# A change to a kernel

A Trainium2 kernel in Tile. Each change is traced through the code before it is run; then its result is given, and at the end why.

## The inputs

From the reference program:

~~~python
D_MODEL = 1024
BATCH = 1
SEQ = 1024
DEPTH = 2
CTX_LEN = 256
GRID_W = 64
MIX_W = D_MODEL
FOURIER_W = MIX_W // 4
FOURIER_GROUPS = 4
FOURIER_GD = FOURIER_W // FOURIER_GROUPS
POOL_W = MIX_W // 4
POOL_WINDOWS = (2, 4, 8, 16)
POOL_GD = POOL_W // len(POOL_WINDOWS)
ATTN_W = MIX_W - FOURIER_W - POOL_W
QK_DIM = 64
V_DIM = 2 * QK_DIM
N_HEADS = ATTN_W // V_DIM
QK_W = N_HEADS * 2 * QK_DIM
Q_BLOCK = 128
ROPE_THETA = 10000.0
EPS = 1e-6
A_OFF = 0
B_OFF = A_OFF + FOURIER_W
Q_OFF = B_OFF + POOL_W
K_OFF = Q_OFF + QK_W
V_OFF = K_OFF + QK_W
G_OFF = V_OFF + ATTN_W
IN_W = G_OFF + MIX_W
kernel_name = "hybrid_fourier_pool_diffattn_dit"
_drawn_inputs = setup_inputs
def setup_inputs(seed: int = 0) -> dict:
    key = jax.random.key(seed)
    ks = jax.random.split(key, 16)
    f32 = jnp.float32
    nrm = lambda k, shape: jax.random.normal(k, shape, dtype=f32)
    return {
        'x': nrm(ks[0], (BATCH, SEQ, D_MODEL)),
        'c': nrm(ks[1], (BATCH, D_MODEL)),
        'ctx': nrm(ks[2], (BATCH, CTX_LEN, D_MODEL)),
        'c_ctx': nrm(ks[3], (D_MODEL,)),
        'norm_g': 1.0 + 0.02 * nrm(ks[4], (DEPTH, D_MODEL)),
        'w_mod': nrm(ks[5], (DEPTH, D_MODEL, 3 * D_MODEL)) * D_MODEL ** -0.5,
        'b_mod': 0.02 * nrm(ks[6], (DEPTH, 3 * D_MODEL)),
        'w_in': nrm(ks[7], (DEPTH, D_MODEL, IN_W)) * D_MODEL ** -0.5,
        'w_fourier': nrm(ks[8], (DEPTH, FOURIER_GROUPS, FOURIER_GD, FOURIER_GD)) * FOURIER_GD ** -0.5,
        'w_pool': nrm(ks[9], (DEPTH, len(POOL_WINDOWS), POOL_GD, POOL_GD)) * POOL_GD ** -0.5,
        'pool_scale': 1.0 + 0.1 * nrm(ks[10], (DEPTH, POOL_W)),
        'qk_norm_g': 1.0 + 0.02 * nrm(ks[11], (DEPTH, 2, QK_DIM)),
        'lam_vecs': 0.1 * nrm(ks[12], (DEPTH, 4, QK_DIM)),
        'subln_g': 1.0 + 0.02 * nrm(ks[13], (DEPTH, V_DIM)),
        'w_out': nrm(ks[14], (DEPTH, MIX_W, D_MODEL)) * MIX_W ** -0.5,
    }
def setup_inputs(seed=0):
    import zlib
    import numpy as np
    out = dict(_drawn_inputs(seed))
    spreads = {}
    factors = {'norm_g': 4.325, 'qk_norm_g': 8.0, 'lam_vecs': 5.691, 'subln_g': 8.0}
    for name, (base, spread) in spreads.items():
        noise = np.random.default_rng([zlib.crc32(name.encode()), seed]).standard_normal(out[name].shape)
        drawn = base * np.exp(spread * noise) if base else spread * noise
        out[name] = jnp.asarray(drawn.astype(out[name].dtype))
    for name, factor in factors.items():
        out[name] = (out[name] * factor).astype(out[name].dtype)
    return out
~~~

## The kernel

This version passes the check below. Parts that the changes do not touch are left out, as marked.

~~~python
import math
import numpy as np
import concourse.bass as bass
import concourse.bacc as bacc
import concourse.tile as tile
from concourse import mybir
from concourse.bass_utils import run_bass_kernel_spmd
F32 = mybir.dt.float32
F32R = mybir.dt.float32r
AF = mybir.ActivationFunctionType
ALU = mybir.AluOpType
AX = mybir.AxisListType
PSUM = bass.MemoryType.PSUM
DRAM = bass.MemoryType.DRAM
D = 1024
SEQ = 1024
CTX = 256
NTOK = SEQ + CTX
KT = D // 128
NH = 4
EPS = 1e-6
MULT, ADD, SUB = ALU.mult, ALU.add, ALU.subtract
GATE_F, IN_A, GATE_P, IN_B, GATE_T0, GATE_T1, IN_K0, IN_K1, IN_Q0, IN_Q1, IN_V0, IN_V1 = range(12)
CHUNK_COL = [2048, 0, 2304, 256, 2560, 2816, 1024, 1280, 512, 768, 1536, 1792]
def build(tc, I, out):
    nc = tc.nc
    pe, act, dve, pool, sp = nc.tensor, nc.scalar, nc.vector, nc.gpsimd, nc.sync
    cpool = tc.alloc_tile_pool(name="const", bufs=1)
    big = tc.alloc_tile_pool(name="big", bufs=28)
    wp = tc.alloc_tile_pool(name="w", bufs=2)
    e2p = tc.alloc_tile_pool(name="e2", bufs=9)
    smp = tc.alloc_tile_pool(name="sm", bufs=12)
    PSP = {}
    drp = tc.alloc_tile_pool(name="dr", bufs=1, space=DRAM)
    cnt = [0]
    def nm(s):
        cnt[0] += 1
        return f"{s}_{cnt[0]}"
    def T5(shape, dt=F32):
        return big.tile(shape, dt, tag="t5", name=nm("t5"))
    def E2(shape=(128, 512), dt=F32):
        return e2p.tile(list(shape), dt, tag="e2", name=nm("e2"))
    def SM(n=1, dt=F32):
        return smp.tile([128, n], dt, tag=f"sm{n}", name=nm("sm"), bufs={1: 16, 4: 14}.get(n, 4))
    def ps_phase(which):
        if PSP:
            PSP["pool"].release()
        PSP["pool"] = tc.alloc_tile_pool(name=nm("ps"), bufs=8 if which == "A" else 2, space=PSUM, reuse_waits="tile")
    def PS(dt=F32):
        return PSP["pool"].tile([128, 1536], dt, tag="S", name=nm("S"))
    def PX(dt=F32, n=512):
        return PSP["pool"].tile([128, n], dt, tag="x", name=nm("x"))
    def C(shape, name, dt=F32):
        return cpool.tile(shape, dt, name=name)
    def const(name, shape, key=None):
        t = C(shape, name)
        act.dma_start(t, I[key or name])
        return t
    cT = C([128, KT, 2], "cT")
    sp.dma_start(cT, I["cT"])
    ones = C([128, 128], "ones")
    dve.memset(ones, 1.0)
    mhalf = C([128, 8], "mhalf")
    dve.memset(mhalf, -0.5)
    sc = C([128, KT, 2], "sc")
    th = SM(16)
    act.activation(th[:, 0:1], ones[:, 0:1], AF.Tanh)
    act.activation(th, cT.rearrange("p k t -> p (k t)"), AF.Tanh, scale=0.5)
    dve.scalar_tensor_tensor(sc.rearrange("p k t -> p (k t)"), th, 1.0, cT.rearrange("p k t -> p (k t)"), ADD, MULT)
    dve.tensor_scalar(sc, sc, 0.5, None, MULT)
    ident = const("ident", [128, 128])
    ngT = const("ngT", [128, 2, KT])
    bmodT = const("bmodT", [128, 2, 16])
    poolw = const("poolw", [128, 2])
    pooledge = const("pooledge", [128, 2, 16])
    pscT = const("pscT", [128, 2, 2])
    identR = C([128, 128], "identR", F32R)
    shiftT = [C([128, KT, 2], f"shiftT{l}") for l in range(2)]
    scaleT = [C([128, KT, 2], f"scaleT{l}") for l in range(2)]
    lamneg = [C([128, 1], f"lamneg{l}") for l in range(2)]
    sublnR = [C([128, 128], f"subln{l}") for l in range(2)]
    xpart = [drp.tile([10, 128, D], F32, name=f"xpart{l}") for l in range(2)]
    x1 = drp.tile([10, 128, D], F32, name="x1")
    qd = [drp.tile([10, 128, 512], F32, name=f"qd{l}") for l in range(2)]
    r1 = C([128, 10], "r1")
    gsd = [drp.tile([10, 128, 512], F32, name=f"gsd{l}") for l in range(2)]
    growd = [[drp.tile([128, D], F32, name=f"growd{l}_{t}") for t in range(2)] for l in range(2)]
    def lam_setup(l):
        lam_init = 0.8 - 0.6 * math.exp(-0.3 * l)
        lv = E2([128, 4, 64])
        act.dma_start(lv.rearrange("p a b -> p (a b)"), I["lam"][l:l + 1].partition_broadcast(128)[:, 0, :])
        pr = E2([128, 2, 64])
        dve.tensor_tensor(pr, lv[:, 0:4:2, :], lv[:, 1:4:2, :], MULT)
        s2 = SM(2)
        dve.tensor_reduce(s2, pr, AX.X, ADD)
        act.activation(s2, s2, AF.Exp)
        t = SM(1)
        dve.tensor_tensor(t, s2[:, 1:2], s2[:, 0:1], SUB)
        dve.tensor_scalar(lamneg[l], t, -lam_init, None, ADD)
        sg = E2([128, 128])
        act.dma_start(sg, I["subln"][l:l + 1].partition_broadcast(128)[:, 0, :])
        dve.tensor_scalar(sublnR[l], sg, 0.5 * (1.0 - lam_init), None, MULT)
    def mod_finish(l, k, sh, scl):
        n = sh.shape[1]
        def cols(t, o):
            return t[:, l, o + k:o + k + n].unsqueeze(2).to_broadcast([128, n, 2])
        dve.tensor_tensor(shiftT[l][:, k:k + n, :], sh, cols(bmodT, 0), ADD)
        t = SM(16)
        tv = t.rearrange("p (k t) -> p k t", t=2)[:, 0:n, :]
        dve.tensor_tensor(tv, scl, cols(bmodT, 8), ADD)
        dve.tensor_scalar(tv, tv, 1.0, None, ADD)
        dve.tensor_tensor(scaleT[l][:, k:k + n, :], tv, cols(ngT, 0), MULT)
    def mod0_load(q):
        ws = []
        for kp in range(KT // 2):
            w = T5([128, 2, 512])
            sp.dma_start(w, I["wmS"][q, 2 * kp:2 * kp + 2].rearrange("k p c -> p k c"))
            ws.append(w)
        return ws
    def mod0_mm(ws, half_way=None):
        ps = PX()
        for k in range(KT):
            if k == KT // 2 and half_way:
                half_way()
            pe.matmul(ps[0:2, :], lhsT=sc[:, k, :], rhs=ws[k // 2][:, k % 2, :], start=(k == 0), stop=(k == KT - 1))
        return ps
    def mod0_fin(q, pm):
        row = E2()
        dve.tensor_copy(row[0:2, :], pm[0:2, :])
        ps = PX()
        psv = ps[:, 0:8].rearrange("p (i c t) -> p i c t", i=2, c=2)
        for i in range(4):
            pe.transpose(ps[:, 2 * i:2 * i + 2], row[0:2, i * 128:i * 128 + 128], ident[0:2, 0:2])
        mod_finish(0, 2 * q, psv[:, 0], psv[:, 1])
    def mod0_acc(ws, acc):
        for k in range(KT):
            for i in range(2):
                w = ws[k // 2][:, k % 2, i * 256:i * 256 + 256]
                for t in range(2):
                    a, sk = acc[:, 2 * i + t, :], sc[:, k, t:t + 1]
                    if k == 0:
                        dve.tensor_scalar(a, w, sk, None, MULT)
                    else:
                        dve.scalar_tensor_tensor(a, w, sk, a, MULT, ADD)
            yield
    def mod0_sum(q, acc):
        ps = PX()
        psv = ps[:, 0:8].rearrange("p (i c t) -> p i c t", i=2, c=2)
        for i in range(2):
            for ct in range(2):
                for t in range(2):
                    pe.matmul(psv[:, i, ct, t:t + 1], lhsT=acc[:, 2 * i + t, ct * 128:ct * 128 + 128],
                              rhs=ones[:, 0:1], start=True, stop=True)
        mod_finish(0, 2 * q, psv[:, 0], psv[:, 1])
    def mod_acc(src, c0, sides, res, eng2=None):
        acc = T5([128, 2, 512])
        res.append(acc)
        ws = []
        def load(kp):
            w = T5([128, 2, 512])
            act.dma_start(w, src[2 * kp:2 * kp + 2, :, c0:c0 + 512].rearrange("k p c -> p k c"))
            ws.append(w)
        load(0)
        load(1)
        yield
        for k in range(KT):
            for s in sides:
                a, w, sk = acc[:, s, :], ws[k // 2][:, k % 2, :], sc[:, k, s:s + 1]
                if k == 0:
                    dve.tensor_scalar(a, w, sk, None, MULT)
                else:
                    dve.scalar_tensor_tensor(a, w, sk, a, MULT, ADD)
            if k % 2 and k // 2 + 2 < KT // 2:
                load(k // 2 + 2)
            yield
    def gate_rows(l, src, c0, sides):
        for hf in range(2):
            accs = []
            yield from mod_acc(src, c0 + hf * 512, sides, accs)
            for s in sides:
                bm = E2()
                sp.dma_start(bm, I["bmodg"][l:l + 1, hf * 512:hf * 512 + 512].partition_broadcast(128)[:, 0, :])
                yield
                yield
                ps = PX()
                pe.matmul(ps, lhsT=ones, rhs=accs[0][:, s, :], start=True, stop=True)
                dve.tensor_tensor(bm, ps, bm, ADD)
                sp.dma_start(growd[l][s][:, hf * 512:hf * 512 + 512], bm)
    def mod1():
        m1 = C([128, 2, KT, 2], "m1")
        m1v = m1.rearrange("p a k t -> p (a k) t")
        def total(q, acc):
            ps = PX()
            psv = ps[:, 0:8].rearrange("p (c t) -> p c t", t=2)
            for ct in range(4):
                for s in range(2):
                    pe.matmul(psv[:, ct, s:s + 1], lhsT=acc[:, s, ct * 128:ct * 128 + 128],
                              rhs=ones[:, 0:1], start=True, stop=True)
            dve.tensor_copy(m1v[:, 4 * q:4 * q + 4, :], psv)
        last = None
        for q in range(4):
            accs = []
            for n, _ in enumerate(mod_acc(I["wmB"], q * 512, (0, 1), accs)):
                if n == 4 and last is not None:
                    total(q - 1, last)
                yield
            last = accs[0]
        for _ in range(3):
            yield
        total(3, last)
        mod_finish(1, 0, m1[:, 0], m1[:, 1])
    def x_load(src, j):
        x = T5([128, D])
        sp.dma_start(x, src[j])
        return x
    def x_rms(x, r):
        ss = SM(2)
        for hf in range(2):
            if hf:
                yield
            sq = E2()
            act.activation(sq, x[:, hf * 512:hf * 512 + 512], AF.Square, accum_out=ss[:, hf:hf + 1])
        pool.tensor_tensor(r, ss[:, 0:1], ss[:, 1:2], ADD)
        pool.tensor_scalar(r, r, 1.0 / D, EPS, MULT, ADD)
        pool.tensor_tensor(r, r, mhalf[:, 0:1], ALU.pow)
    GROUPS = {0: (0, 1, 2, 3), 1: (4, 5, 6, 7), 2: (8, 9)}
    def h_block(l, k, g, xn, H, on_act=False):
        tiles = GROUPS[g]
        s = 1 if g == 2 else 0
        n = 128 * len(tiles)
        c0 = tiles[0] * 128
        ps = PX()
        for i, j in enumerate(tiles):
            pe.transpose(ps[:, i * 128:i * 128 + 128], xn[j][:, k * 128:k * 128 + 128], ident)
        hf = E2()
        sc1, sh1 = scaleT[l][:, k, s:s + 1], shiftT[l][:, k, s:s + 1]
        if on_act:
            act.activation(hf[:, :n], ps[:, :n], AF.Identity, scale=sc1, bias=sh1)
        else:
            dve.tensor_scalar(hf[:, :n], ps[:, :n], sc1, sh1, MULT, ADD)
        act.activation(H[k][0][:, c0:c0 + n], hf[:, :n], AF.Copy)
        eng = dve if g == 2 else pool
        eng.tensor_tensor(H[k][1][:, c0:c0 + n], hf[:, :n], H[k][0][:, c0:c0 + n].bitcast(F32), SUB)
    wsrc = []
    for l in range(2):
# ... lines 246 to 250 left out
    def w_dma():
        if wsrc:
            src, a, b = wsrc.pop(0)
            sts = []
            for hf in range(2):
                st = wp.tile([128, a // 2, b], F32, tag="st", name=nm("st"), bufs=2)
                sp.dma_start(st, src[:, hf * (a // 2):(hf + 1) * (a // 2), :])
                sts.append(st)
            wst.append((sts, a, b))
    def w_pieces(lo_eng):
        sts, a, b = wst.pop(0)
        hi = wp.tile([128, a, b], F32R, tag="wh", name=nm("wh"))
        lo = wp.tile([128, a, b], F32R, tag="wl", name=nm("wl"))
        wready.append((hi, lo))
        for hf, st in enumerate(sts):
            sl = slice(hf * (a // 2), (hf + 1) * (a // 2))
            act.activation(hi[:, sl, :], st, AF.Copy)
            lo_eng[hf].tensor_tensor(lo[:, sl, :], st, hi[:, sl, :].bitcast(F32), SUB)
            yield
    def w_split(lo_eng=(dve, pool)):
        if wst:
            for _ in w_pieces(lo_eng):
                pass
    def w_get(*lo_eng):
        w_split(*lo_eng)
        w_dma()
        return wready.pop(0)
    def cols(ntok):
        return [(c0, min(512, ntok - c0)) for c0 in range(0, ntok, 512)]
    def proj_T_k(ps, H, W, ct, ntok, k, only=None):
        n = 3 * k
        for wi, hi in ((0, 0), (0, 1), (1, 0)):
            for p, (c0, m) in zip(ps, cols(ntok)):
                if only is None or c0 // 512 in only:
                    pe.matmul(p[:, :m], lhsT=W[wi][:, k, ct * 128:ct * 128 + 128],
                              rhs=H[k][hi][:, c0:c0 + m], start=(n == 0), stop=(n == 3 * KT - 1))
            n += 1
    def proj_T(H, W, ct, ntok, *parts):
        ps = [PX() for _ in cols(ntok)]
        for part in parts or (None,):
            for k in range(KT):
                proj_T_k(ps, H, W, ct, ntok, k, part)
        return ps
    def proj_tok(H, W, npair, post):
        for p in range(npair):
            bank = PX()
            for i in range(2):
                j = 2 * p + i
                n = 0
                for k in range(KT):
                    for hi, wi in ((0, 0), (0, 1), (1, 0)):
                        pe.matmul(bank[:, i * 256:i * 256 + 256], lhsT=H[k][hi][:, j * 128:j * 128 + 128],
                                  rhs=W[wi][:, k, :], start=(n == 0), stop=(n == 3 * KT - 1))
                        n += 1
            post(p, bank)
    def fourier_tabs(l):
        tabs = [E2([128, 4, 128]) for _ in range(5)]
        for i in range(4):
            sp.dma_start(tabs[i], I["dft"][:, i])
        sp.dma_start(tabs[4], I["dftc"])
        return tabs
    def fourier_load(l, ct):
        cs = E2([128, 4, 128])
        sp.dma_start(cs[:, 0:2, :], I["cd"])
        sp.dma_start(cs[:, 2, :], I["wfb"][l, ct])
        return cs
    def fourier_mix(cs):
        M, Ml = [T5([128, 2, 256], F32R) for _ in range(2)]
        ps = PX()
        for i in range(2):
            pe.matmul(ps[:, i * 128:i * 128 + 128], lhsT=cs[:, i, :], rhs=cs[:, 2, :], start=True, stop=True)
        act.activation(M[:, 1, 0:128], ps[:, 128:256], AF.Copy)
        act.activation(M[:, 1, 128:256], ps[:, 0:128], AF.Copy)
        act.activation(M[:, 0, 0:128], ps[:, 0:128], AF.Copy)
        act.activation(M[:, 0, 128:256], ps[:, 128:256], AF.Copy, scale=-1.0)
        dve.tensor_tensor(Ml[:, 1, 0:128], ps[:, 128:256], M[:, 1, 0:128].bitcast(F32), SUB)
        dve.tensor_tensor(Ml[:, 1, 128:256], ps[:, 0:128], M[:, 1, 128:256].bitcast(F32), SUB)
        pool.tensor_copy(Ml[:, 0, 0:128], Ml[:, 1, 128:256].bitcast(F32))
        pool.tensor_scalar(Ml[:, 0, 128:256], Ml[:, 1, 0:128].bitcast(F32), -1.0, 0.0, MULT, ADD)
        return M, Ml
    def fourier_fft(A, ntok):
        RT = math.sqrt(0.5)
        F = T5([128, 10, 128])
        s = E2()
        d = E2([128, 4, 128])
        dve.tensor_tensor(s, A[:, 0:512], A[:, 512:1024], ADD)
        pool.tensor_tensor(d.rearrange("p a b -> p (a b)"), A[:, 0:512], A[:, 512:1024], SUB)
        e = E2([128, 4, 128])
        ev = e.rearrange("p a b -> p (a b)")
        dve.tensor_tensor(ev[:, 0:256], s[:, 0:256], s[:, 256:512], ADD)
        dve.tensor_tensor(F[:, 4:6, :].rearrange("p a b -> p (a b)"), s[:, 0:256], s[:, 256:512], SUB)
        dve.tensor_tensor(F[:, 0, :], e[:, 0, :], e[:, 1, :], ADD)
        dve.tensor_tensor(F[:, 1, :], e[:, 0, :], e[:, 1, :], SUB)
        pool.tensor_tensor(e[:, 2, :], d[:, 1, :], d[:, 3, :], SUB)
        pool.tensor_tensor(e[:, 3, :], d[:, 1, :], d[:, 3, :], ADD)
        dve.scalar_tensor_tensor(F[:, 2, :], e[:, 2, :], RT, d[:, 0, :], MULT, ADD)
        dve.scalar_tensor_tensor(F[:, 6, :], e[:, 2, :], -RT, d[:, 0, :], MULT, ADD)
        dve.scalar_tensor_tensor(F[:, 3, :], e[:, 3, :], -RT, d[:, 2, :], MULT, SUB)
        dve.scalar_tensor_tensor(F[:, 7, :], e[:, 3, :], -RT, d[:, 2, :], MULT, ADD)
        if ntok > SEQ:
            dve.tensor_tensor(F[:, 8, :], A[:, 1024:1152], A[:, 1152:1280], ADD)
            dve.tensor_tensor(F[:, 9, :], A[:, 1024:1152], A[:, 1152:1280], SUB)
        n = ntok // 128
        hi, lo = [T5([128, 10, 128], F32R) for _ in range(2)]
        act.activation(hi[:, :n, :], F[:, :n, :], AF.Copy)
        pool.tensor_tensor(lo[:, :n, :], F[:, :n, :], hi[:, :n, :].bitcast(F32), SUB)
        return hi, lo
    def fourier_chan(F, M, ntok):
        U = [T5([128, 4, 256]) for _ in range(2)]
        def pair(z0, m0, z1, m1):
            ps = PX()
            for i, z, m in ((0, z0, m0), (1, z1, m1)):
                for n, (f, w) in enumerate(((0, 0), (0, 1), (1, 0))):
                    pe.matmul(ps[:, i * 256:i * 256 + 256], lhsT=F[f][:, z, :], rhs=M[w][:, m, :], start=(n == 0), stop=(n == 2))
            return ps[:, 0:256], ps[:, 256:512]
        a, b = pair(0, 0, 1, 0)
        act.activation(U[0][:, 0, :], a, AF.Copy)
        act.activation(U[1][:, 0, :], b, AF.Copy)
        for k in (1, 2, 3):
            a, b = pair(2 * k, 0, 2 * k + 1, 1)
            c = E2([128, 256])
            act.activation(c, b, AF.Copy)
            hi, lo = U[0][:, k, :], U[1][:, 4 - k, :]
            if k == 2:
                hi, lo = lo, hi
            dve.tensor_tensor(hi, a, c, ADD)
            dve.tensor_tensor(lo, a, c, SUB)
        if ntok > SEQ:
            V = T5([128, 2, 256])
            a, b = pair(8, 0, 9, 0)
            act.activation(V[:, 0, :], a, AF.Copy)
            act.activation(V[:, 1, :], b, AF.Copy)
            U.append(V)
        return U
    def fourier_tok(Us, tabs, gs, ntok):
        zf = T5([128, NTOK])
        def part2(half, U):
            py = PX()
            for i in range(4 if half < 2 else 2):
                if half < 2:
                    co, si = tabs[half][:, i, :], tabs[2 + half][:, i, :]
                else:
                    co, si = tabs[4][:, i, :], tabs[4][:, 2 + i, :]
                pe.matmul(py[:, i * 128:i * 128 + 128], lhsT=U[:, i, 0:128], rhs=co, start=True, stop=False)
                pe.matmul(py[:, i * 128:i * 128 + 128], lhsT=U[:, i, 128:256], rhs=si, start=False, stop=True)
            if half < 2:
                def v(t):
                    return t[:, 0:SEQ].rearrange("p (b a) -> p a b", a=8)[:, half * 4:half * 4 + 4, :]
                yv = py.rearrange("p (a b) -> p a b", a=4)
            else:
                def v(t):
                    return t[:, SEQ:NTOK].rearrange("p (b a) -> p a b", a=2)
                yv = py[:, 0:256].rearrange("p (a b) -> p a b", a=2)
            dve.tensor_tensor(v(zf), yv, v(gs), MULT)
        for half, U in enumerate(Us):
            part2(half, U)
        hi = T5([128, NTOK], F32R)
        lo = T5([128, NTOK], F32R)
        act.activation(hi[:, :ntok], zf[:, :ntok], AF.Copy)
        pool.tensor_tensor(lo[:, :ntok], zf[:, :ntok], hi[:, :ntok].bitcast(F32), SUB)
        return hi, lo
    def pooling(l, ct, wpb, gs, b, ntok):
        psc = pscT[:, l, ct:ct + 1]
        zs = []
        for c0, L in ((0, SEQ), (SEQ, CTX)):
            if c0 >= ntok:
                continue
            Lp = L + 16
            new = T5 if c0 == 0 else E2
            u = new([128, Lp])
            dve.memset(u[:, 0:8], 0.0)
            dve.memset(u[:, 8 + L:Lp], 0.0)
            for q0 in range(0, L, 512):
                m = min(512, L - q0)
                ps = PX()
                pe.matmul(ps[:, :m], lhsT=wpb, rhs=b[:, c0 + q0:c0 + q0 + m], start=True, stop=True)
                act.activation(u[:, 8 + q0:8 + q0 + m], ps[:, :m], AF.Copy, scale=psc)
            s2 = new([128, Lp])
            s4 = new([128, Lp])
            dve.tensor_tensor(s2[:, 1:Lp], u[:, 0:Lp - 1], u[:, 1:Lp], ADD)
            if ct == 0:
                pool.tensor_tensor(s4[64:128, 2:Lp - 1], s2[64:128, 1:Lp - 2], s2[64:128, 3:Lp], ADD)
            else:
                dve.tensor_tensor(s4[:, 2:Lp - 1], s2[:, 1:Lp - 2], s2[:, 3:Lp], ADD)
                dve.tensor_tensor(s2[:, 4:Lp - 3], s4[:, 2:Lp - 5], s4[:, 6:Lp - 1], ADD)
                dve.tensor_tensor(s4[64:128, 8:Lp - 8], s2[64:128, 4:Lp - 12], s2[64:128, 12:Lp - 4], ADD)
            for part, t in ((slice(0, 64), s2), (slice(64, 128), s4)):
                ed = SM(16)
                for e0, o in ((8, 0), (L, 8)):
                    dve.tensor_tensor(ed[part, o:o + 8], t[part, e0:e0 + 8], pooledge[part, ct, o:o + 8], MULT)
                    dve.tensor_tensor(ed[part, o:o + 8], ed[part, o:o + 8], u[part, e0:e0 + 8], SUB)
                dve.scalar_tensor_tensor(u[part, 8:8 + L], t[part, 8:8 + L], poolw[part, ct:ct + 1],
                                         u[part, 8:8 + L], MULT, SUB)
                for e0, o in ((8, 0), (L, 8)):
                    dve.tensor_copy(u[part, e0:e0 + 8], ed[part, o:o + 8])
            dve.tensor_tensor(u[:, 8:8 + L], u[:, 8:8 + L], gs[:, c0:c0 + L], MULT)
            zs.append((u, c0, L))
        hi = T5([128, NTOK], F32R)
        lo = T5([128, NTOK], F32R)
        for u, c0, L in zs:
            act.activation(hi[:, c0:c0 + L], u[:, 8:8 + L], AF.Copy)
            (dve if ct else pool).tensor_tensor(lo[:, c0:c0 + L], u[:, 8:8 + L], hi[:, c0:c0 + L].bitcast(F32), SUB)
        return hi, lo
    def layer(l, src, dst, carry):
        full = l == 0
        ntokA = NTOK if full else SEQ
        npA = ntokA // 256
        nA = ntokA // 128
        def gate_post(ps):
            t = T5([128, NTOK])
            g = T5([128, NTOK])
            for p, (c0, m) in zip(ps, cols(ntokA)):
                act.activation(t[:, c0:c0 + m], p[:, :m], AF.Tanh, scale=0.5)
                dve.scalar_tensor_tensor(g[:, c0:c0 + m], t[:, c0:c0 + m], 1.0, p[:, :m], ADD, MULT)
            return g
        def copy_post(ps):
            t = T5([128, NTOK])
            for p, (c0, m) in zip(ps, cols(ntokA)):
                act.activation(t[:, c0:c0 + m], p[:, :m], AF.Copy)
            return t
        ps_phase("A")
        H = [None] * KT
        def newH(k):
            if H[k] is None:
                H[k] = [T5([128, NTOK], F32R) for _ in range(2)]
        if full:
            xn, rx = {}, {}
            def x_in(*js):
                for j in js:
                    xn[j] = x_load(src, j)
            def rms(*js):
                for j in js:
                    rx[j] = SM(1)
                    for _ in x_rms(xn[j], rx[j]):
                        pass
            def norm(*js):
                for j in js:
                    dve.tensor_scalar(xn[j], xn[j], rx[j], None, MULT)
            def hb(k, g, on_act):
                newH(k)
                h_block(l, k, g, xn, H, on_act)
            def gk(k, *gs):
                for ct in range(2):
                    proj_T_k(psg[ct], H, W, ct, ntokA, k, gs)
            wm = [mod0_load(q) for q in range(3)]
            w_dma()
            x_in(0, 1, 2, 3, 4, 5, 6, 7, 8, 9)
            ms = [mod0_mm(wm[0])]
            ms.append(mod0_mm(wm[1], lambda: mod0_fin(0, ms[0])))
            ms.append(mod0_mm(wm[2], lambda: mod0_fin(1, ms[1])))
            w_split()
            W = wready.pop(0)
            a3 = T5([128, 4, 256])
            psg = [[PX() for _ in cols(ntokA)] for _ in range(2)]
            items = [(k, g) for g in (0, 1, 2) for k in range(6)] + [(k, g) for k in (6, 7) for g in (0, 1, 2)]
            at = {n: [] for n in range(len(items))}
            at[0] += [lambda: rms(0, 1, 2, 3), lambda: norm(0, 1), lambda: mod0_fin(2, ms[2]), lambda: norm(2, 3)]
            for n, j in enumerate((4, 5, 6, 7, 8, 9)):
                at[n] += [lambda j=j: rms(j)]
                at[n + 1] += [lambda j=j: norm(j)]
# ... lines 511 to 532 left out
        else:
# ... lines 534 to 541 left out
            W = wready.pop(0)
            for k in range(k, KT):
                newH(k)
                h_block(l, k, 0, xn, H)
            psg = [[PX() for _ in cols(ntokA)] for _ in range(2)]
            hb = iter(range(KT))
            for k in range(KT):
                if k >= KT - 1:
                    h_block(l, next(hb), 1, xn, H)
                for ct in range(2):
                    proj_T_k(psg[ct], H, W, ct, ntokA, k, (0,))
                if k in (0, 1, 3, 7):
                    next(tail, None)
                if k == 1:
                    w_split()
                    w_dma()
                if k == 7:
                    css = [fourier_load(l, ct) for ct in range(2)]
            for k in range(-2, KT + 0):
                if (h := next(hb, None)) is not None:
                    h_block(l, h, 1, xn, H)
                if 0 <= k < KT:
                    for ct in range(2):
                        proj_T_k(psg[ct], H, W, ct, ntokA, k, (1,))
                if 0 <= k - 0 < KT:
                    h_block(l, k - 0, 2, xn, H)
        if not full:
            tabs = fourier_tabs(l)
        Ms = [fourier_mix(cs) for cs in css]
        gF = [gate_post(p) for p in psg]
        W = w_get()
        FF = []
        for ct in range(2):
            ps = proj_T(H, W, ct, ntokA, *[(0,), (1,), (2,)][:3 if full else 2]) if ct == 0 else proj_T(H, W, ct, ntokA)
            a = copy_post(ps)
            FF.append(fourier_fft(a, ntokA))
        W = w_get()
        gP, zr = [], []
        for ct in range(2):
            Us = fourier_chan(FF[ct], Ms[ct], ntokA)
            gP.append(gate_post(proj_T(H, W, ct, ntokA)))
            zr.append(fourier_tok(Us, tabs, gF[ct], ntokA))
        wpb = [E2([128, 128]) for _ in range(2)]
        for ct in range(2):
            sp.dma_start(wpb[ct], I["wpb"][l, ct])
        lam_setup(l)
        bg = gate_rows(0, I["wmG"], 0, (0, 1)) if full else gate_rows(1, I["wmB"], 2048, (0,))
        W = w_get()
        bb = []
        for ct in range(2):
            ps = proj_T(H, W, ct, ntokA)
            for _ in range(7):
                next(bg, None)
            bb.append(copy_post(ps))
        def tok_gate(c):
            def post(p, bank):
                t = E2()
                act.activation(t, bank, AF.Tanh, scale=0.5)
                g = E2()
                dve.scalar_tensor_tensor(g, t, 1.0, bank, ADD, MULT)
                pool.tensor_tensor(g.rearrange("p (a b) -> p a b", b=128), g.rearrange("p (a b) -> p a b", b=128),
                                   sublnR[l].unsqueeze(1).to_broadcast([128, 4, 128]), MULT)
                for i in range(2):
                    sp.dma_start(gsd[l][2 * p + i, :, c * 256:c * 256 + 256], g[:, i * 256:i * 256 + 256])
                for _ in range(3):
                    next(bg, None)
            return post
        W = w_get()
        tg = tok_gate(0)
        def pool_mix(ct):
            zr.append(pooling(l, ct, wpb[ct], gP[ct], bb[ct], ntokA))
        def post(p, bank):
            tg(p, bank)
            if p == npA - 1:
                for _ in bg:
                    pass
                pool_mix(0)
        proj_tok(H, W, npA, post)
        W = w_get()
        pool_mix(1)
        proj_tok(H, W, npA, tok_gate(1))
        bg = mod1() if full else iter(())
        xs = []
        def r_load(n):
            if n < 2 * nA:
                hf, j = divmod(n, nA)
                x = E2()
                sp.dma_start(x, src[j][:, hf * 512:hf * 512 + 512])
                xs.append(x)
        r_load(0)
        r_load(1)
        def grow_load(hf):
            gs = []
            for s in range(2 if full else 1):
                g = E2()
                sp.dma_start(g, growd[l][s][:, hf * 512:hf * 512 + 512])
                gs.append(g)
            return gs
        grow_next = grow_load(0)
        for hf in range(2):
            W = w_get()
            sl = slice(hf * 512, hf * 512 + 512)
            grow = grow_next
            for j in range(nA):
# ... lines 646 to 649 left out
                for k in range(4):
                    for zi, wi in ((0, 0), (0, 1), (1, 0)):
                        pe.matmul(ps, lhsT=zr[k][zi][:, j * 128:j * 128 + 128], rhs=W[wi][:, k, :],
                                  start=(n == 0), stop=(n == 11))
                        n += 1
                t = E2()
                dve.tensor_tensor(t, ps, grow[0 if j < 8 else 1], MULT)
                x = xs.pop(0)
# ... lines 658 to 661 left out
        gq = e2p.tile([128, 256], F32, tag="gq", name=nm("gq"), bufs=1)
        sp.dma_start(gq, I["qkg"][l:l + 1].partition_broadcast(128)[:, 0, :])
        rt = [E2([128, 8, 64]) for _ in range(2)]
        sp.dma_start(rt[0], I["rcos"])
        sp.dma_start(rt[1], I["rsin"])
        tabs = []
        for qk in range(2):
            for cs in range(2):
                t = E2([128, 8, 64])
                o = (qk * 2 + cs) * 64
                pool.tensor_tensor(t, rt[cs], gq[:, o:o + 64].unsqueeze(1).to_broadcast([128, 8, 64]), MULT)
                tabs.append(t)
        rq = smp.tile([128, 10, 8], F32, tag="rq", name=nm("rq"), bufs=1)
        ks = {}
        late = []
        def k_late():
            if late:
                p, c, t1, ss = late.pop()
                t3 = t1.rearrange("p t m e -> p (t m) e")
                dve.tensor_tensor(t3, t3, ss.unsqueeze(2).to_broadcast([128, 8, 64]), MULT)
                for m in range(4):
                    kd = ks[4 * c + m][:, 2 * p:2 * p + 2, :]
                    act.activation(kd[:, :, 0:64], t1[:, :, m, :], AF.Copy)
                    (dve if m % 2 else pool).tensor_tensor(kd[:, :, 64:128], t1[:, :, m, :], kd[:, :, 0:64].bitcast(F32), SUB)
        def qk_post(qk, c):
            def post(p, bank):
                sq = E2()
                act.activation(sq, bank, AF.Square)
                ss = SM(8)
                dve.tensor_reduce(ss, sq.rearrange("p (a b) -> p a b", b=64), AX.X, ADD)
                pool.tensor_scalar(ss, ss, 1.0 / 64, EPS, MULT, ADD)
                pool.tensor_tensor(ss, ss, mhalf, ALU.pow)
                if qk == 0:
                    pool.tensor_scalar(rq[:, 2 * p:2 * p + 2, 4 * c:4 * c + 4],
                                       ss.rearrange("p (a b) -> p a b", b=4), 0.125, 0.0, MULT, ADD)
                b3 = bank.rearrange("p (t m e) -> p t m e", t=2, m=4)
                t1 = E2([128, 2, 4, 64])
                if p < 4:
                    cg = tabs[qk * 2][:, 2 * p:2 * p + 2, :].unsqueeze(2).to_broadcast([128, 2, 4, 64])
                    dve.tensor_tensor(t1, b3, cg, MULT)
                    t2 = sq.rearrange("p (t m e) -> p t m e", t=2, m=4)
                    for o in range(2):
                        sg = tabs[qk * 2 + 1][:, 2 * p:2 * p + 2, 32 * o:32 * o + 32].unsqueeze(2)
                        dve.tensor_tensor(t2[:, :, :, 32 * o:32 * o + 32], b3[:, :, :, 32 * (1 - o):32 * (1 - o) + 32],
                                          sg.to_broadcast([128, 2, 4, 32]), MULT)
                    pool.tensor_tensor(t1, t1, t2, ADD)
                else:
                    g = gq[:, qk * 128:qk * 128 + 64].unsqueeze(1).to_broadcast([128, 8, 64])
                    dve.tensor_tensor(t1.rearrange("p t m e -> p (t m) e"), bank.rearrange("p (a e) -> p a e", e=64), g, MULT)
                if qk == 0:
                    for i in range(2):
                        sp.dma_start(qd[l][2 * p + i, :, c * 256:c * 256 + 256], t1[:, i].rearrange("p m e -> p (m e)"))
                else:
                    k_late()
                    late.append((p, c, t1, ss))
                next(bg, None)
            return post
        for c in range(2):
            W = w_get()
# ... lines 721 to 724 left out
        for c in range(2):
            W = w_get()
            proj_tok(H, W, npA, qk_post(0, c))
        st = {}
        def q_load(j):
            new = T5 if j >= 8 else E2
            q = new([128, 512])
            sp.dma_start(q, qd[l][j])
            gsr = new([128, 512])
            sp.dma_start(gsr, gsd[l][j])
            st[j] = dict(g=gsr, q=q)
        kT = []
        def k_trans(m, t0):
            if t0 == 0:
                kT.append(T5([128, NTOK], F32R))
            n = min(4, 10 - t0)
            ps = PX(F32R)
            for i in range(n):
                pe.transpose(ps[:, i * 128:i * 128 + 128], ks[m][:, t0 + i, :], identR)
            src, dst = ps[:, :n * 128].bitcast(F32), kT[m][:, t0 * 128:(t0 + n) * 128]
            if (3 * m + t0 // 4) % 2:
                dve.tensor_copy(dst, src)
            else:
                act.activation(dst, src, AF.Copy)
        def heads(u):
            return (u[1],) if u[1] >= 0 else range(NH)
        def q_split(u, half=0):
# ... lines 752 to 755 left out
            for h in hs[2 * half:2 * half + 2:2]:
                n = min(2, len(hs))
                if n == 1:
                    qs = e2p.tile([128, 2, 192], F32R, tag="qs", name=nm("qs"), bufs=2)
# ... lines 760 to 762 left out
                dve.tensor_copy(qs[:, :, 0:64], qv)
                dve.tensor_tensor(qs[:, :, 64:128], qv, qs[:, :, 0:64].bitcast(F32), SUB)
                dve.tensor_copy(qs[:, :, 128:192], qs[:, :, 0:64].bitcast(F32))
                s["qs"] += [qs[:, 2 * i:2 * i + 2, :] for i in range(n)]
        def q_trans(u, half=0):
            s = st[u]
            one = len(s["qs"]) == 1
            for i in range(2 * half, min(2 * half + 2, len(s["qs"]))):
                qs = s["qs"][i]
                ps = PX(F32R)
                for m in range(2):
                    for f in range(2):
                        o = (m * 2 + f) * 128
                        pe.transpose(ps[:, o:o + 128], qs[:, m, 64 * f:64 * f + 128], identR)
                if one:
                    qT = E2([128, 4, 128], F32R)
                else:
                    if i % 2 == 0:
                        t = T5([128, 8, 128], F32R)
                    qT = t[:, 4 * (i % 2):4 * (i % 2) + 4, :]
                act.activation(qT.rearrange("p a b -> p (a b)"), ps.bitcast(F32), AF.Copy)
                s["qT"].append(qT)
        def rng(u):
            return (SEQ, CTX) if u[0] >= 8 else (0, NTOK)
        def score(u, m):
            s = st[u]
            k0, nk = rng(u)
            S = PS()
            for i, h in enumerate(heads(u)):
                for f in range(2):
                    for c in range(0, nk, 512):
                        n = min(512, nk - c)
                        pe.matmul(S[:, i * nk + c:i * nk + c + n], lhsT=s["qT"][i][:, m * 2 + f, :],
                                  rhs=kT[2 * h + m][:, k0 + c:k0 + c + n], start=(f == 0), stop=(f == 1))
            s["S%d" % m] = S
        def row_max(u, m):
            s = st[u]
            hs, nk = heads(u), rng(u)[1]
            nh = len(hs)
            S = s["S%d" % m]
            mx = SM(nh)
            dve.tensor_reduce(mx, S[:, :nh * nk].rearrange("p (h k) -> p h k", h=nh), AX.X, ALU.max)
            nb = SM(nh)
            rqs = rq[:, u[0], 2 * hs[0] + m:2 * hs[-1] + m + 1:2]
            dve.scalar_tensor_tensor(nb, mx, -1.0, rqs, MULT, MULT)
            s["S"].append((S, nb, rqs))
        def expo(u, m):
# ... lines 810 to 812 left out
            if u == units[0]:
                p = wp.tile([128, NTOK], F32, tag="wl" if m else "wh", name=nm("p"))
# ... lines 815 to 846 left out
        def p_trans(u, t0):
# ... lines 848 to 857 left out
            PT = s["PT"][:, t0:t0 + n, :].rearrange("p a b -> p (a b)")
# ... lines 859 to 891 left out
        def z_out(u):
            s = st[u]
            for i, h in enumerate(heads(u)):
                g = st[u[0]]["g"][:, h * 128:h * 128 + 128]
                dve.scalar_tensor_tensor(g, s["o"][:, i * 128:i * 128 + 128], s["r"][:, i:i + 1], g, MULT, MULT)
        def z_trans(j):
            s = st[j]
            ps = PX()
            for h in range(NH):
                pe.transpose(ps[:, h * 128:h * 128 + 128], s["g"][:, h * 128:h * 128 + 128], ident)
            zh = E2([128, 4, 128], F32R)
            zl = E2([128, 4, 128], F32R)
            act.activation(zh.rearrange("p a b -> p (a b)"), ps, AF.Copy)
            s["zh"], s["zl"], s["zp"] = zh, zl, ps
        def z_low(j):
            s = st[j]
            dve.tensor_tensor(s["zl"].rearrange("p a b -> p (a b)"), s["zp"],
                              s["zh"].rearrange("p a b -> p (a b)").bitcast(F32), SUB)
        def out_load(j):
            st[j]["x"] = T5([128, D])
            sp.dma_start(st[j]["x"], xpart[l][j])
        PIECES = [(0, 512, 2), (512, 512, 3)]
        ENDS = {} if full else {6: [(0, 256, 3), (256, 256, 5), (512, 256, 5), (768, 256, 6)],
# ... lines 915 to 933 left out
        def tile_rms(j):
            x = st[j]["x"]
            yield from x_rms(x, r1[:, j:j + 1])
            if j in (4, 5, 6, 7):
                kept[j] = x
                yield
                dve.tensor_scalar(x, x, r1[:, j:j + 1], None, MULT)
# ... lines 941 to 947 left out
        N = len(units)
# ... lines 949 to 957 left out
            def post(p, bank):
                bv = bank.rearrange("p (t h e) -> p t h e", t=2, h=2)
                for hh in range(2):
                    act.activation(vs[hh][:, 2 * p:2 * p + 2, :], bv[:, :, hh, :], AF.Copy)
                for _ in range(5):
                    if k_groups:
                        k_trans(*k_groups.pop(0))
                if between:
                    next(between)
                elif p == 2:
                    q_split(units[0])
                    q_split(units[1])
                elif p == 4:
                    q_trans(units[0])
            proj_tok(H, W, 5, post)
        def step(i):
# ... lines 974 to 1034 left out
            if full and 3 in fin:
                rms.append(tile_rms(fin[3]))
            yield
        def early():
            for n, _ in enumerate(step(0)):
                yield
                if n == 1:
                    yield
            one = step(1)
            next(one)
            yield
            combine(units[0])
            yield
            for _ in one:
                pass
# ... lines 1050 to 1055 left out
        def wa_split():
            for _ in range(2):
                yield from w_pieces((pool, pool))
                Wa.append(wready.pop(0))
                w_dma()
        wa = wa_split()
        for _ in steps:
            pass
        grow = [T5([128, D]) for _ in range(2 if full else 1)]
        for s, g in enumerate(grow):
            sp.dma_start(g, growd[l][s])
        for i in range(2, N):
            for n, _ in enumerate(step(i)):
                if n == 1 and i >= 4:
                    next(wa, None)
# ... lines 1071 to 1097 left out
        _, tail = layer(1, x1, out, carry)
        for _ in tail:
# ... lines 1100 to 1103 left out
def _tables():
# ... lines 1105 to 1108 left out
    col = np.tile(np.arange(64), rows).astype(f4)
    ar = (row[:, None] * inv[None, :]).astype(f4).astype(np.float64)
    ac = (col[:, None] * inv[None, :]).astype(f4).astype(np.float64)
    ang = np.concatenate([ar, ac, ar, ac], axis=-1)
    sign = np.concatenate([-np.ones(32), np.ones(32)])
    t = {}
    lay = lambda v: np.ascontiguousarray(v.reshape(8, 128, 64).transpose(1, 0, 2)).astype(f4)
# ... lines 1116 to 1118 left out
    def dft(L, nk1):
        k = np.arange(nk1)[None, :, None] + nk1 * np.arange(128)[None, None, :]
        a = 2 * np.pi * ((n2 * k) % L) / L
        s = 0.5 / math.sqrt(L * 64)
        return np.cos(a) * s, np.sin(a) * s
# ... lines 1124 to 1138 left out
    for g, w in enumerate((2, 4, 8, 16)):
        ct, p0 = g // 2, 64 * (g % 2)
        lo, hi = w // 2, w - w // 2 - 1
        pw[p0:p0 + 64, ct] = 1.0 / w
        for e in range(16):
            L = 256
            tt = e if e < 8 else L - 16 + e
            n = min(tt + hi, L - 1) - max(tt - lo, 0) + 1
            pedge[p0:p0 + 64, ct, e] = 1.0 / n
    t["poolw"] = pw.astype(f4)
    t["pooledge"] = pedge.astype(f4)
    return t
def _layout(x, c, ctx, c_ctx, norm_g, w_mod, b_mod, w_in, w_fourier, w_pool, pool_scale,
            qk_norm_g, lam_vecs, subln_g, w_out):
    A = lambda v: np.asarray(v)
    a = dict(_tables())
    a["x"] = np.concatenate([A(x)[0], A(ctx)[0]], axis=0).reshape(10, 128, D)
    a["cT"] = np.stack([A(c)[0], A(c_ctx)], axis=-1).reshape(8, 128, 2).transpose(1, 0, 2)
    a["ngT"] = A(norm_g).reshape(2, 8, 128).transpose(2, 0, 1)
    wm = A(w_mod)
    a["wmS"] = wm[0, :, :2048].reshape(8, 128, 2, 4, 256).transpose(3, 0, 1, 2, 4).reshape(4, 8, 128, 512)
    a["wmG"] = wm[0, :, 2048:].reshape(8, 128, 1024)
    a["wmB"] = wm[1].reshape(8, 128, 3072)
    bm = A(b_mod)
    a["bmodT"] = bm[:, :2048].reshape(2, 16, 128).transpose(2, 0, 1)
    a["bmodg"] = bm[:, 2048:]
    perm = np.arange(64).reshape(2, 2, 16).transpose(1, 0, 2).reshape(64)
    wi = A(w_in)
    cols = []
    for ch in range(12):
        cc = np.arange(CHUNK_COL[ch], CHUNK_COL[ch] + 256)
        if ch in (IN_K0, IN_K1, IN_Q0, IN_Q1):
            cc = cc.reshape(4, 64)[:, perm].reshape(256)
        cols.append(cc)
    w = wi[:, :, np.concatenate(cols)].reshape(2, 8, 128, 12, 256)
    a["w_in"] = w.transpose(0, 3, 2, 1, 4)
    for key, src in (("wfb", A(w_fourier)), ("wpb", A(w_pool))):
        bd = np.zeros((2, 2, 128, 128), np.float32)
        for g in range(4):
            s = slice(64 * (g % 2), 64 * (g % 2) + 64)
            bd[:, g // 2, s, s] = src[:, g]
        a[key] = bd
    a["pscT"] = A(pool_scale).reshape(2, 2, 128).transpose(2, 0, 1)
    g = A(qk_norm_g)[:, :, perm]
    gsw = np.concatenate([g[:, :, 32:], g[:, :, :32]], axis=-1)
    a["qkg"] = np.stack([g, gsw], axis=2).reshape(2, 256)
    a["lam"] = A(lam_vecs).reshape(2, 256)
    a["subln"] = A(subln_g)
    a["w_out"] = A(w_out).reshape(2, 2, 4, 128, 2, 512).transpose(0, 1, 4, 3, 2, 5)
    return {k: np.ascontiguousarray(v) for k, v in a.items()}
def kernel(**inputs):
    arrays = _layout(**inputs)
    nc = bacc.Bacc("TRN2", target_bir_lowering=False, num_devices=1)
    I = {k: nc.dram_tensor(f"in_{k}_dram", v.shape, mybir.dt.from_np(v.dtype), kind="ExternalInput").ap()
         for k, v in arrays.items()}
    out = nc.dram_tensor("out_0_dram", (8, 128, D), mybir.dt.float32, kind="ExternalOutput").ap()
    with tile.TileContext(nc) as tc:
        build(tc, I, out)
    r = run_bass_kernel_spmd(nc, [{f"in_{k}_dram": v for k, v in arrays.items()}], core_ids=[0])
    return r.results[0]["out_0_dram"].reshape(1, SEQ, D)
~~~

## The check

Each version is built for the chip and then run in the instruction-level simulator with its race detector on. The run must end, and the outputs must be finite and agree with the reference within bounds. A version can fail by a data race, a semaphore race, a deadlock, NaN or inf, wrong values, a read of memory that it has not written, or a refusal by the build. The simulator fills memory that was never written with NaN and refuses most reads of bytes that still belong to an earlier tile. Tile gives a tile its slot at its first write; tiles of one tag take their slots in the order in which the code first writes them, while other ready work may be reordered; a deadlock over slots is found when the kernel is built. The race detector takes semaphore waits and drains, with what follows from them, as order. Queue order serves between TensorE's matmuls and transposes, except in the row-tile case below; on another engine it does not order a compute instruction's write after an earlier compute instruction's read, whatever the distance. It also counts as data races, when nothing orders them, two engines on one PSUM bank and 32-partition quadrant, reads included; two matmuls from different row tiles of one tiling mode into one bank and quadrant; and two Pool instructions in which different Q7 cores both read or both write the same 16 partitions, the cores being counted from each operand's start partition. A wait on an engine's compute instruction covers its earlier compute instructions. Most reads of SBUF or PSUM bytes last written under another tensor's name are refused, padding included.

## Change 1, to the kernel above

~~~diff
--- before.py
+++ after.py
@@ -423,7 +423,8 @@
             for q0 in range(0, L, 512):
                 m = min(512, L - q0)
                 ps = PX()
-                pe.matmul(ps[:, :m], lhsT=wpb, rhs=b[:, c0 + q0:c0 + q0 + m], start=True, stop=True)
+                for n, (wi, hi) in enumerate(((0, 0), (0, 1), (1, 0))):
+                    pe.matmul(ps[:, :m], lhsT=wpb[:, wi, :], rhs=b[hi][:, c0 + q0:c0 + q0 + m], start=(n == 0), stop=(n == 2))
                 act.activation(u[:, 8 + q0:8 + q0 + m], ps[:, :m], AF.Copy, scale=psc)
             s2 = new([128, Lp])
             s4 = new([128, Lp])
@@ -581,9 +582,12 @@
             Us = fourier_chan(FF[ct], Ms[ct], ntokA)
             gP.append(gate_post(proj_T(H, W, ct, ntokA)))
             zr.append(fourier_tok(Us, tabs, gF[ct], ntokA))
-        wpb = [E2([128, 128]) for _ in range(2)]
+        wps = E2([128, 2, 128])
+        sp.dma_start(wps, I["wpb"][l])
+        wpb = [E2([128, 2, 128], F32R) for _ in range(2)]
         for ct in range(2):
-            sp.dma_start(wpb[ct], I["wpb"][l, ct])
+            act.activation(wpb[ct][:, 0, :], wps[:, ct, :], AF.Copy)
+            pool.tensor_tensor(wpb[ct][:, 1, :], wps[:, ct, :], wpb[ct][:, 0, :].bitcast(F32), SUB)
         lam_setup(l)
         bg = gate_rows(0, I["wmG"], 0, (0, 1)) if full else gate_rows(1, I["wmB"], 2048, (0,))
         W = w_get()
@@ -592,7 +596,11 @@
             ps = proj_T(H, W, ct, ntokA)
             for _ in range(7):
                 next(bg, None)
-            bb.append(copy_post(ps))
+            b = [T5([128, NTOK], F32R) for _ in range(2)]
+            for p, (c0, m) in zip(ps, cols(ntokA)):
+                act.activation(b[0][:, c0:c0 + m], p[:, :m], AF.Copy)
+                dve.tensor_tensor(b[1][:, c0:c0 + m], p[:, :m], b[0][:, c0:c0 + m].bitcast(F32), SUB)
+            bb.append(b)
         def tok_gate(c):
             def post(p, bank):
                 t = E2()
@@ -1178,6 +1186,7 @@
             s = slice(64 * (g % 2), 64 * (g % 2) + 64)
             bd[:, g // 2, s, s] = src[:, g]
         a[key] = bd
+    a["wpb"] = a["wpb"].transpose(0, 2, 1, 3)
     a["pscT"] = A(pool_scale).reshape(2, 2, 128).transpose(2, 0, 1)
     g = A(qk_norm_g)[:, :, perm]
     gsw = np.concatenate([g[:, :, 32:], g[:, :, :32]], axis=-1)
~~~

### Trace

1. The diff, in order.
 - `pooling`: one fp32 matmul per chunk becomes three, with `wpb[:, wi, :]` and `b[hi]`. It touches PSUM tag "x".
 - `layer`, weights: two `E2([128, 128])` loads become one `E2` staging tile `wps`, plus two `E2([128, 2, 128], F32R)` tiles written by `act` and `pool`.
 - `layer`, `bb` loop: `copy_post`'s one T5 per `ct` becomes two F32R T5 tiles, `b[0]` by `act` and `b[1]` by `dve`. It touches tag "t5", `bufs=28`.
 - `_layout`: `wpb` is transposed to (2, 128, 2, 128).

2. Pooling matmuls. The pairs (wi, hi) are (0,0), (0,1), (1,0): high×high, high×low, low×high. `start=(n == 0)` and `stop=(n == 2)` form one group per fresh `PX`, m = 512, 512, 256 in layer 0 and 512, 512 in layer 1. The group owns its bank, so no second start clears its bits. Weights are [128, 128] F32R, moving operands [128, m] F32R, both written as F32R. The arithmetic is sound.

3. Layout. `bd` has shape (2 layers, 2 ct, 128, 128). `transpose(0, 2, 1, 3)` gives (layer, row, ct, column), so `I["wpb"][l]` is [128, 2, 128] and matches `wps`. `_layout` ends with `ascontiguousarray`. `wps[:, ct, :]` is the block-diagonal matrix formerly at `[l, ct]`.

4. Weight split. `act.activation(wpb[ct][:, 0, :], wps[:, ct, :], AF.Copy)` writes the high half. `pool.tensor_tensor(wpb[ct][:, 1, :], ...)` reads `wps` and that half, all SBUF, which GpSimd may access. Both halves are filled before the first matmul reads them. E2 holds `wps` briefly and the two `wpb` tiles as before; each is 1024 bytes inside a 2048-byte slot, so the pool's size does not move. `lam_setup`'s `lv`, `pr` and `sg` are short-lived. Closed.

5. Split of b. `dve.tensor_tensor(b[1]..., p[:, :m], b[0]..., SUB)` has one PSUM input and one SBUF input, legal on VectorE (the Trainium skill's PSUM page allows at most one tensor input from PSUM). It needs the `act` write of `b[0]`, so the two readers of the bank are ordered by data. All columns up to `ntokA` are written, and pooling reads no further. Closed for races and for unwritten reads.

6. Question: do two more T5 tiles fit 28 slots? Holders entering the `bb` loop in layer 0:
 - H: 8 pairs, 16 slots, still to be read by the later `proj_tok` calls.
 - `gP`: 2, read by `pooling`.
 - `zr`: `fourier_tok` returns T5 `hi, lo`, so 4 over two `ct`, read in the output projection.
 The sum is 22. `gF`, `Ms`, `FF`, `Us`, `zf` and the `t` of `gate_post` have had their last reads in earlier code and can leave.

7. `bg` in layer 0 is `gate_rows(0, I["wmG"], 0, (0, 1))`. Its yields, hf = 0: next 1 runs `load(0)`, `load(1)`; nexts 2 to 7 run k = 0 to 5, with `load(2)` at k = 1 and `load(3)` at k = 3. So the seven nexts at ct = 0 end after k = 5. Tag order so far: w0, w1, acc, w2, w3. Then `b` of ct = 0: 22 + acc + w2 + w3 + 2 = 27. It fits.

8. ct = 1, nexts 8 to 14:
 - 8 is k = 6 and 9 is k = 7.
 - 10 loads `bm` for s = 0, and 11 is the second bare yield.
 - 12 does the s = 0 matmul and loads `bm` for s = 1; 13 is a bare yield.
 - 14 does the s = 1 matmul, the last read of the first `acc`, then enters hf = 1: `acc = T5(...)` is called but not written, and `load(0)`, `load(1)` write two new tiles.
 Only after that does the loop write `b[0]` and `b[1]` of ct = 1. The new `acc` is first written at next 15, by `dve.tensor_scalar(a, w, sk, None, MULT)` at k = 0, in the next `proj_tok`.

9. First-write order in tag "t5" there: w0, w1 (hf = 1), b[0], b[1] (ct = 1), acc (hf = 1). Occupancy with the first `acc` and its four weight tiles gone: 22 + 2 (`b` of ct = 0) = 24; w0, w1 make 26; the new pair makes 28. `acc` is the 29th.
 In the passing code `bb` held one tile per `ct`: 22 + 1 + 2 + 1 + 1 = 27, so the old code fitted with one slot over. The change adds two.

10. Can some holder leave before `acc` is written?
 - w0 and w1 are released only after k = 0 to 3, whose instructions write or read `acc`. They wait on it.
 - H needs its later projections, K, Q and V included. Those lie behind `post`, whose PSUM "x" tiles follow the code's order.
 - `zr` needs the output projection, later still.
 - `gP` needs pooling, whose `u` is a T5 first written after `acc`.
 - `b` of ct = 0 is read last by pooling's matmuls. Those write PSUM, not T5, so could they run early? Their `PX` tiles carry tag "x", and `gate_rows` of hf = 1 has its own `ps = PX()` matmuls earlier in that order, with `rhs=accs[0][:, s, :]`. `for _ in bg: pass` stands before `pool_mix(0)`, so pooling's banks come after banks that need `acc`. Blocked.
 - `b` of ct = 1 is read by `pool_mix(1)`, later again.
 Every holder waits, directly or through tag order, on `acc`, and `acc` waits for a holder: a cycle.

11. Could reordering save it, by putting `acc` ahead of `b[1]`? Tiles of one tag are first written in the code's order, so `acc` cannot overtake. Left-out lines 511 to 532 belong to the opening of layer 0; they could only add holders, not remove the 28 counted here.

12. Remaining places, layer 1: sides is `(0,)`, so nexts 13 and 14 already run k = 0 and 1 of hf = 1 and write `acc` and `load(2)` before the second pair. Occupancy is 24 + acc + w1 + w2 = 27, then `b[0]` takes 28 and `b[1]` waits for w1, which is still read at k = 2 and 3.
 Pooling itself: 26 + `u` = 27, then the `b` pair leaves after its matmuls and `s2`, `s4` fit. No fault in pooling.

13. Weighing: layout, split, operand legality and ordering hold. The slot count in layer 0 does not: 28 tiles are held while the 29th, on which their releases hang, is required. This follows from code order rather than timing, so the build should find the deadlock before anything is simulated.

Verdict before the run: it deadlocks (chance of passing: 5 in 100).

### Result

The version deadlocked.

~~~text
DeadlockException: Deadlock detected!
Tile t5_282_1618 (needed by I-1697, InstTensorScalarPtr from kernel.py::170) is waiting for a slot of tag 't5' of pool 'big' (bufs=28); all of that tag's slots are held by t5_106_397, t5_107_398, t5_114_424, t5_115_425, t5_144_656, t5_145_657, t5_159_719, t5_160_720, t5_224_1186, t5_229_1220, t5_230_1221, t5_246_1354, t5_251_1388, t5_252_1389, t5_273_1519, t5_274_1520, t5_283_1619, t5_284_1621, t5_285_1623, t5_286_1624, t5_68_295, t5_69_296, t5_82_328, t5_83_329, t5_90_349, t5_91_350, t5_98_370, t5_99_371.
If the tiles on a line above must be live at the same time, raise bufs= for their tag or give some of them another tag.
  line 1204, in kernel: with tile.TileContext(nc) as tc:
~~~

## Trying a fix

Steps 8 to 10 found it. Waiting t5_282_1618 is the second acc; holders t5_283_1619 and t5_284_1621 are its weights, t5_273_1519, t5_274_1520, t5_285_1623 and t5_286_1624 the b pairs, and the other 22 are H, gP and zr. acc must precede the last pair.

~~~diff
--- before.py
+++ after.py
@@ -595,5 +595,5 @@
         for ct in range(2):
             ps = proj_T(H, W, ct, ntokA)
-            for _ in range(7):
+            for _ in range(20 if ct else 7):
                 next(bg, None)
             b = [T5([128, NTOK], F32R) for _ in range(2)]
~~~

With 27 nexts gate_rows ends before the second b pair is written. Its work has 28 - 24 = 4 slots, and acc with two weight tiles needs 3; later loads reuse freed slots. The second pair then makes 26. Pooling adds u and s2, reaching 28, and s4 waits for the first pair, whose last matmul needs only PSUM. The projection keeps at most 3 of 8 banks meanwhile. Remaining risk: left-out holders or a hidden numeric or race fault. Chance of passing: 86 in 100.

The patched version passed the check.

The run confirms that the patched version builds, ends and agrees with the reference; it was not run on a chip. The patch cures the fault and keeps the whole split. It gives up the interleaving of `gate_rows` with the token projection: `next(bg, None)` in that `tok_gate` now finds nothing left. Layer 1 is drained early too. "acc must precede the last pair" is stricter than the fault requires. By the same count, `acc` written after `b[0]` but before `b[1]` would be the 28th tile, and a weight tile would have to leave before `b[1]`. An earlier release of one of the other holders would also break the cycle. In layer 0 the patch drains `gate_rows` further than the fault requires: after k = 5 of hf = 1 only `acc` and one weight tile are held beside the 24, and the second pair fits.

## Why change 1 failed

The deciding rule is the check's: a slot is given at a tile's first write, and tiles of one tag are first written in code order. A tile that a generator has created but not yet written therefore stands behind every tile of its tag that the code writes in between.

The late write of `acc` is in the passing kernel too. There `bb.append(copy_post(ps))` took one tile per `ct`, so the count with `acc` was 27 of 28, and that spare slot protected these lines.

On a chip. The build stops while the instructions are being ordered, so no program exists and nothing reaches a chip.

The trace in hindsight. Steps 9 and 10 decided it: the count of holders with `acc` as the 29th tile, and the cycle of releases. Both hold. The message settles step 11's doubt, since the left-out opening of layer 0 adds no holder to the 28. The first run stopped in the build and tested nothing else. The pass of the patched version bears out steps 2 to 5 (arithmetic, layout, split, operand legality) and pooling's slots in step 12. Step 12's order of writes in layer 1 was not run, because the patch changes that order as well.

To carry over. When a change splits a long-lived tile into a high and low pair, recount that tag's slots at each first write. Include tiles that an interleaved generator has created but not yet written, and check whether the holders' releases depend on those writes.
